# Finer-grained stores of the prompt attention output to DRAM at the end of the attention block

A Trainium2 kernel in raw Bass, reviewed for correctness before it was run.

## The reference

~~~python
import math
import jax
import jax.numpy as jnp
from jax import lax
import numpy as np
D_MODEL = 1024
BATCH = 1
SEQ = 1024
DEPTH = 1
DEC_BATCH = 8
DEC_SEQ = 1
PAST_LEN = 4096
PAGE_SIZE = 128
N_META = 16
SSD_HEADS = 8
SSD_HEAD_DIM = 64
SSD_WIDTH = SSD_HEADS * SSD_HEAD_DIM
SSD_GROUPS = 2
D_STATE = 64
CONV_W = 4
CONV_DIM = SSD_WIDTH + 2 * SSD_GROUPS * D_STATE
SSD_CHUNK = 128
MLA_HEADS = 8
QK_NOPE = 64
QK_ROPE = 32
QK_DIM = QK_NOPE + QK_ROPE
V_DIM = 64
MLA_WIDTH = MLA_HEADS * V_DIM
Q_LORA = 384
KV_LORA = 256
ROPE_THETA = 10000.0
Q_BLOCK = 128
ATTN_SCALE = QK_DIM ** -0.5
D_FF = -(-8 * D_MODEL // (3 * 256)) * 256
EPS = 1e-6
IN_COLS = SSD_WIDTH + CONV_DIM + SSD_HEADS + Q_LORA + KV_LORA + QK_ROPE
IN_SPLITS = (SSD_WIDTH, SSD_WIDTH + CONV_DIM, SSD_WIDTH + CONV_DIM + SSD_HEADS,
             SSD_WIDTH + CONV_DIM + SSD_HEADS + Q_LORA, IN_COLS - QK_ROPE)
kernel_name = 'hybrid_ssd_mla_meta_decoder_step'
def rmsnorm(x, g):
    xf = x.astype(jnp.float32)
    r = lax.rsqrt(jnp.mean(xf * xf, axis=-1, keepdims=True) + EPS)
    return (xf * r * g.astype(jnp.float32)).astype(x.dtype)
def rope_angles(pos):
    inv = ROPE_THETA ** (-jnp.arange(QK_ROPE // 2, dtype=jnp.float32) * (2.0 / QK_ROPE))
    ang = pos.astype(jnp.float32)[:, None] * inv[None, :]
    return jnp.cos(ang), jnp.sin(ang)
def apply_rope(x, cos, sin):
    xf = x.astype(jnp.float32)
    x1, x2 = xf[..., :QK_ROPE // 2], xf[..., QK_ROPE // 2:]
    return jnp.concatenate([x1 * cos - x2 * sin, x1 * sin + x2 * cos], axis=-1).astype(x.dtype)
def head_gain(g_nope, g_rope):
    return jnp.concatenate([g_nope, g_rope, g_rope], axis=-1)
def project(x, g, w):
    return jnp.split(rmsnorm(x, g) @ w, IN_SPLITS, axis=-1)
def causal_conv(xpad, w, b):
    L = xpad.shape[1] - (CONV_W - 1)
    out = b
    for k in range(CONV_W):
        out = out + xpad[:, k:k + L] * w[k]
    return out
def ssd_scan(x, dt, A, Bm, Cm, h0, chunk):
    b, l, h, p = x.shape
    n = Bm.shape[-1]
    c = l // chunk
    rep = h // Bm.shape[2]
    Bh = jnp.repeat(Bm.astype(jnp.float32), rep, axis=2).reshape(b, c, chunk, h, n)
    Ch = jnp.repeat(Cm.astype(jnp.float32), rep, axis=2).reshape(b, c, chunk, h, n)
    xf = x.astype(jnp.float32).reshape(b, c, chunk, h, p)
    dtc = dt.reshape(b, c, chunk, h)
    acs = jnp.cumsum(dtc * A, axis=2)
    seg = acs[:, :, :, None, :] - acs[:, :, None, :, :]
    causal = jnp.tril(jnp.ones((chunk, chunk), dtype=bool))[None, None, :, :, None]
    Lmat = jnp.exp(jnp.where(causal, seg, -jnp.inf))
    scores = jnp.einsum('bcihn,bcjhn->bcijh', Ch, Bh) * Lmat * dtc[:, :, None, :, :]
    y_diag = jnp.einsum('bcijh,bcjhp->bcihp', scores, xf)
    decay = jnp.exp(acs[:, :, -1:, :] - acs)
    states = jnp.einsum('bcjhn,bcjh,bcjhp->bchpn', Bh, decay * dtc, xf)
    chunk_decay = jnp.exp(acs[:, :, -1, :])
    def step(hc, inp):
        st, dec = inp
        return hc * dec[:, :, None, None] + st, hc
    h_final, h_in = lax.scan(step, h0.astype(jnp.float32),
                             (jnp.transpose(states, (1, 0, 2, 3, 4)), jnp.transpose(chunk_decay, (1, 0, 2))))
    h_in = jnp.transpose(h_in, (1, 0, 2, 3, 4))
    y_off = jnp.einsum('bcihn,bchpn,bcih->bcihp', Ch, h_in, jnp.exp(acs))
    return (y_diag + y_off).reshape(b, l, h, p), h_final
def ssd_branch(z, xpad, dt_raw, h0, segments, conv_w, conv_b, dt_bias, a_log, d_skip, norm_g):
    xa = jax.nn.silu(causal_conv(xpad, conv_w, conv_b))
    b, t = xa.shape[:2]
    gn = SSD_GROUPS * D_STATE
    xs = xa[..., :SSD_WIDTH].reshape(b, t, SSD_HEADS, SSD_HEAD_DIM)
    Bm = xa[..., SSD_WIDTH:SSD_WIDTH + gn].reshape(b, t, SSD_GROUPS, D_STATE)
    Cm = xa[..., SSD_WIDTH + gn:].reshape(b, t, SSD_GROUPS, D_STATE)
    dt = jax.nn.softplus(dt_raw.astype(jnp.float32) + dt_bias.astype(jnp.float32))
    A = -jnp.exp(a_log.astype(jnp.float32))
    ys = []
    h = h0.astype(jnp.float32)
    start = 0
    for length, chunk in segments:
        sl = slice(start, start + length)
        y, h = ssd_scan(xs[:, sl], dt[:, sl], A, Bm[:, sl], Cm[:, sl], h, chunk)
        ys.append(y)
        start += length
    y = jnp.concatenate(ys, axis=1)
    y = y + d_skip.astype(jnp.float32)[:, None] * xs.astype(jnp.float32)
    y = y.reshape(b, t, SSD_WIDTH) * jax.nn.silu(z.astype(jnp.float32))
    yg = y.reshape(b, t, SSD_GROUPS, SSD_WIDTH // SSD_GROUPS)
    yg = yg * lax.rsqrt(jnp.mean(yg * yg, axis=-1, keepdims=True) + EPS)
    out = (yg.reshape(b, t, SSD_WIDTH) * norm_g.astype(jnp.float32)).astype(z.dtype)
    return out, h, xpad[:, -(CONV_W - 1):]
def mla_queries(c_q, g_qn, w_uq, cos, sin, gq):
    b, t = c_q.shape[:2]
    q = (rmsnorm(c_q, g_qn) @ w_uq).reshape(b, t, MLA_HEADS, QK_DIM)
    q = jnp.concatenate([q[..., :QK_NOPE], apply_rope(q[..., QK_NOPE:], cos, sin)], axis=-1)
    return rmsnorm(q, gq)
def mla_keys_values(lat, kr, w_ukv, gk):
    b, t = lat.shape[:2]
    kv = (lat @ w_ukv).reshape(b, t, MLA_HEADS, QK_NOPE + V_DIM)
    kr_h = jnp.broadcast_to(kr[:, :, None, :], (b, t, MLA_HEADS, QK_ROPE)).astype(kv.dtype)
    k = jnp.concatenate([kv[..., :QK_NOPE], kr_h], axis=-1)
    return rmsnorm(k, gk), kv[..., QK_NOPE:]
def block_causal_attention(q, k, v):
    b, t, h, _ = q.shape
    nb = -(-t // Q_BLOCK)
    tp = nb * Q_BLOCK
    pad = ((0, 0), (0, tp - t), (0, 0), (0, 0))
    qp, kp, vp = jnp.pad(q, pad), jnp.pad(k, pad), jnp.pad(v, pad)
    kpos = jnp.arange(tp)
    def blk(start):
        qb = lax.dynamic_slice_in_dim(qp, start, Q_BLOCK, axis=1)
        s = jnp.einsum('bqhd,bkhd->bhqk', qb, kp).astype(jnp.float32) * ATTN_SCALE
        qpos = start + jnp.arange(Q_BLOCK)
        s = jnp.where(kpos[None, :] <= qpos[:, None], s, -jnp.inf)
        p = jax.nn.softmax(s, axis=-1)
        return jnp.einsum('bhqk,bkhd->bqhd', p.astype(vp.dtype), vp)
    o = lax.map(blk, jnp.arange(nb) * Q_BLOCK)
    return jnp.transpose(o, (1, 0, 2, 3, 4)).reshape(b, tp, h, V_DIM)[:, :t]
def paged_attention(q, k_new, v_new, lat_pool, kr_pool, layer, page_table, w_ukv, gk):
    b, s, h, _ = q.shape
    qf = q.astype(jnp.float32)
    def update(carry, k, v, mask):
        m, l, acc = carry
        sc = jnp.einsum('bshd,bkhd->bhsk', qf, k.astype(jnp.float32)) * ATTN_SCALE
        if mask is not None:
            sc = jnp.where(mask, sc, -jnp.inf)
        m_new = jnp.maximum(m, jnp.max(sc, axis=-1))
        p = jnp.exp(sc - m_new[..., None])
        corr = jnp.exp(m - m_new)
        acc = acc * corr[..., None] + jnp.einsum('bhsk,bkhd->bhsd', p, v.astype(jnp.float32))
        return m_new, l * corr + jnp.sum(p, axis=-1), acc
    def page_step(carry, pids):
        k, v = mla_keys_values(lat_pool[layer, pids], kr_pool[layer, pids], w_ukv, gk)
        return update(carry, k, v, None), None
    init = (jnp.full((b, h, s), -jnp.inf, jnp.float32), jnp.zeros((b, h, s), jnp.float32),
            jnp.zeros((b, h, s, V_DIM), jnp.float32))
    carry, _ = lax.scan(page_step, init, page_table.T)
    causal = jnp.tril(jnp.ones((s, s), dtype=bool))[None, None]
    m, l, acc = update(carry, k_new, v_new, causal)
    o = acc / l[..., None]
    return jnp.transpose(o, (0, 2, 1, 3)).astype(q.dtype)
def finish_layer(x, ssd_out, att, mla_out_g, w_out, ffn_norm_g, w_gate, w_up, w_down):
    b, t = x.shape[:2]
    mla_out = rmsnorm(att.reshape(b, t, MLA_WIDTH), mla_out_g)
    h = x + jnp.concatenate([ssd_out, mla_out], axis=-1) @ w_out
    n = rmsnorm(h, ffn_norm_g)
    return h + (jax.nn.silu(n @ w_gate) * (n @ w_up)) @ w_down
def setup_inputs(seed: int = 0) -> dict:
    key = jax.random.key(seed)
    ks = jax.random.split(key, 32)
    def nrm(i, shape, scale):
        return jax.random.normal(ks[i], shape, jnp.float32) * scale
    def gain(i, shape):
        return 1.0 + nrm(i, shape, 0.02)
    L = DEPTH
    n_pages = PAST_LEN // PAGE_SIZE
    n_used = DEC_BATCH * n_pages
    n_pool = n_used + max(1, n_used // 4)
    page_table = jax.random.permutation(ks[0], n_pool)[:n_used].reshape(DEC_BATCH, n_pages).astype(jnp.int32)
    dt0 = jnp.exp(jax.random.uniform(ks[1], (L, SSD_HEADS), jnp.float32,
                                     minval=math.log(1e-3), maxval=math.log(1e-1)))
    dt_bias = dt0 + jnp.log(-jnp.expm1(-dt0))
    a_log = jnp.log(jax.random.uniform(ks[2], (L, SSD_HEADS), jnp.float32, minval=1.0, maxval=16.0))
    mix = SSD_WIDTH + MLA_WIDTH
    return {
        'x_prompt': nrm(3, (BATCH, SEQ, D_MODEL), 1.0),
        'x_sample': nrm(4, (DEC_BATCH, DEC_SEQ, D_MODEL), 1.0),
        'cache_kv_latent': nrm(5, (L, n_pool, PAGE_SIZE, KV_LORA), 1.0),
        'cache_k_rope': nrm(6, (L, n_pool, PAGE_SIZE, QK_ROPE), 1.0),
        'state_conv': nrm(7, (L, DEC_BATCH, CONV_W - 1, CONV_DIM), 1.0),
        'state_ssm': nrm(8, (L, DEC_BATCH, SSD_HEADS, SSD_HEAD_DIM, D_STATE), 0.1),
        'page_table': page_table,
        'meta_tokens': nrm(9, (N_META, D_MODEL), 1.0),
        'attn_norm_g': gain(10, (L, D_MODEL)),
        'w_in': nrm(11, (L, D_MODEL, IN_COLS), D_MODEL ** -0.5),
        'conv_w': nrm(12, (L, CONV_W, CONV_DIM), CONV_W ** -0.5),
        'conv_b': nrm(13, (L, CONV_DIM), 0.02),
        'dt_bias': dt_bias,
        'a_log': a_log,
        'd_skip': gain(14, (L, SSD_HEADS)),
        'ssd_norm_g': gain(15, (L, SSD_WIDTH)),
        'q_norm_g': gain(16, (L, Q_LORA)),
        'w_uq': nrm(17, (L, Q_LORA, MLA_HEADS * QK_DIM), Q_LORA ** -0.5),
        'kv_norm_g': gain(18, (L, KV_LORA)),
        'w_ukv': nrm(19, (L, KV_LORA, MLA_HEADS * (QK_NOPE + V_DIM)), KV_LORA ** -0.5),
        'q_head_g_nope': gain(20, (L, QK_NOPE)),
        'q_head_g_rope': gain(21, (L, QK_ROPE // 2)),
        'k_head_g_nope': gain(22, (L, QK_NOPE)),
        'k_head_g_rope': gain(23, (L, QK_ROPE // 2)),
        'mla_out_g': gain(24, (L, MLA_WIDTH)),
        'w_out': nrm(25, (L, mix, D_MODEL), mix ** -0.5),
        'ffn_norm_g': gain(26, (L, D_MODEL)),
        'w_gate': nrm(27, (L, D_MODEL, D_FF), D_MODEL ** -0.5),
        'w_up': nrm(28, (L, D_MODEL, D_FF), D_MODEL ** -0.5),
        'w_down': nrm(29, (L, D_FF, D_MODEL), D_FF ** -0.5),
    }
def reference(x_prompt, x_sample, cache_kv_latent, cache_k_rope, state_conv, state_ssm, page_table,
              meta_tokens, attn_norm_g, w_in, conv_w, conv_b, dt_bias, a_log, d_skip, ssd_norm_g,
              q_norm_g, w_uq, kv_norm_g, w_ukv, q_head_g_nope, q_head_g_rope, k_head_g_nope,
              k_head_g_rope, mla_out_g, w_out, ffn_norm_g, w_gate, w_up, w_down):
    b = x_prompt.shape[0]
    hp = jnp.concatenate([jnp.broadcast_to(meta_tokens[None].astype(x_prompt.dtype), (b, N_META, D_MODEL)),
                          x_prompt], axis=1)
    hs = x_sample
    t = hp.shape[1]
    s = hs.shape[1]
    past = page_table.shape[1] * cache_kv_latent.shape[2]
    cos_p, sin_p = rope_angles(jnp.arange(t))
    cos_s, sin_s = rope_angles(past + jnp.arange(s))
    lat_p_l, kr_p_l, conv_p_l, ssm_p_l = [], [], [], []
    lat_s_l, kr_s_l, conv_s_l, ssm_s_l = [], [], [], []
    for l in range(DEPTH):
        gq = head_gain(q_head_g_nope[l], q_head_g_rope[l])
        gk = head_gain(k_head_g_nope[l], k_head_g_rope[l])
        ssd_w = (conv_w[l], conv_b[l], dt_bias[l], a_log[l], d_skip[l], ssd_norm_g[l])
        ffn_w = (mla_out_g[l], w_out[l], ffn_norm_g[l], w_gate[l], w_up[l], w_down[l])
        z, xbc, dt_raw, c_q, c_kv, kr_raw = project(hp, attn_norm_g[l], w_in[l])
        xpad = jnp.concatenate([jnp.zeros((b, CONV_W - 1, CONV_DIM), xbc.dtype), xbc], axis=1)
        h0 = jnp.zeros((b, SSD_HEADS, SSD_HEAD_DIM, D_STATE), jnp.float32)
        ssd_p, h_p, conv_p = ssd_branch(z, xpad, dt_raw, h0, ((N_META, N_META), (t - N_META, SSD_CHUNK)), *ssd_w)
        lat_p = rmsnorm(c_kv, kv_norm_g[l])
        kr_p = apply_rope(kr_raw, cos_p[None], sin_p[None])
        q = mla_queries(c_q, q_norm_g[l], w_uq[l], cos_p[None, :, None], sin_p[None, :, None], gq)
        k, v = mla_keys_values(lat_p, kr_p, w_ukv[l], gk)
        att_p = block_causal_attention(q, k, v)
        hp = finish_layer(hp, ssd_p, att_p, *ffn_w)
        z, xbc, dt_raw, c_q, c_kv, kr_raw = project(hs, attn_norm_g[l], w_in[l])
        xpad = jnp.concatenate([state_conv[l].astype(xbc.dtype), xbc], axis=1)
        ssd_s, h_s, conv_s = ssd_branch(z, xpad, dt_raw, state_ssm[l], ((s, s),), *ssd_w)
        lat_s = rmsnorm(c_kv, kv_norm_g[l])
        kr_s = apply_rope(kr_raw, cos_s[None], sin_s[None])
        q = mla_queries(c_q, q_norm_g[l], w_uq[l], cos_s[None, :, None], sin_s[None, :, None], gq)
        k, v = mla_keys_values(lat_s, kr_s, w_ukv[l], gk)
        att_s = paged_attention(q, k, v, cache_kv_latent, cache_k_rope, l, page_table, w_ukv[l], gk)
        hs = finish_layer(hs, ssd_s, att_s, *ffn_w)
        lat_p_l.append(lat_p)
        kr_p_l.append(kr_p)
        conv_p_l.append(conv_p)
        ssm_p_l.append(h_p.astype(x_prompt.dtype))
        lat_s_l.append(lat_s)
        kr_s_l.append(kr_s)
        conv_s_l.append(conv_s)
        ssm_s_l.append(h_s.astype(state_ssm.dtype))
    y_prompt = hp[:, N_META:]
    y_sample = hs
    return (y_prompt, y_sample,
            jnp.stack(lat_p_l), jnp.stack(kr_p_l), jnp.stack(conv_p_l), jnp.stack(ssm_p_l),
            jnp.stack(lat_s_l), jnp.stack(kr_s_l), jnp.stack(conv_s_l), jnp.stack(ssm_s_l))
_drawn_inputs = setup_inputs
def setup_inputs(seed=0):
    import zlib
    import numpy as np
    out = dict(_drawn_inputs(seed))
    spreads = {}
    factors = {'d_skip': 5.622,
     'ssd_norm_g': 4.692,
     'q_norm_g': 5.393,
     'kv_norm_g': 2.828,
     'q_head_g_nope': 5.968,
     'q_head_g_rope': 8.0,
     'k_head_g_nope': 7.156,
     'k_head_g_rope': 8.0,
     'mla_out_g': 5.331,
     'ffn_norm_g': 5.0}
    for name, (base, spread) in spreads.items():
        noise = np.random.default_rng([zlib.crc32(name.encode()), seed]).standard_normal(out[name].shape)
        drawn = base * np.exp(spread * noise) if base else spread * noise
        out[name] = jnp.asarray(drawn.astype(out[name].dtype))
    for name, factor in factors.items():
        out[name] = (out[name] * factor).astype(out[name].dtype)
    return out
~~~

## The kernel before

This version passed the check below.

Parts that the change does not touch are left out, as marked.

~~~python
import math
from contextlib import ExitStack
import concourse.bass as bass
from concourse import mybir
F32 = mybir.dt.float32
F32R = mybir.dt.float32r
I32 = mybir.dt.int32
ALU = mybir.AluOpType
ACT = mybir.ActivationFunctionType
AXX = mybir.AxisListType.X
RMAX = bass.bass_isa.ReduceOp.max
ds = bass.ds
P = 128
D = 1024
KD = D // P
META = 16
SEQ = 1024
T = META + SEQ
NS = 8
TOK = T + NS
NT = SEQ // P
ODD = META + NS
SH, SP_, SN, SG = 8, 64, 64, 2
SW = SH * SP_
CONV = SW + 2 * SG * SN
CT = CONV // P
H, NOPE, ROPE, VD = 8, 64, 32, 64
HALF = ROPE // 2
QK = NOPE + ROPE
QL, KL = 384, 256
FF = 2816
IN = SW + CONV + SH + QL + KL + ROPE
C_XBC, C_DT, C_KV = SW, SW + CONV, SW + CONV + SH + QL
N_DQ, N_KV = SH + QL, KL + ROPE
PAGE, NPG = 128, 32
LATW = KL + ROPE
EPS = 1e-6
SCALE = QK ** -0.5
NEG = -1e30
KM = (SW + H * VD) // P
N_SMALLS = 15
CW0 = 3 * 8
N_TAPS = CW0 + 5
N_ODD_STORES = 7
POOL_TWO, ACT_TWO, DVE_TWO = 16, 2, 24
# ... lines 46 to 70 left out
def tiles_block(nc, a, s, regions, loads):
    ctx = ExitStack()
    sb = lambda name, shape: ctx.enter_context(nc.sbuf_tensor("t_" + name, shape, F32))
    sems = []
    def sem(name):
        sems.append(nc.alloc_semaphore("t_" + name))
        return sems[-1]
    ps = ctx.enter_context(nc.psum_tensor("t_ps", [P, 8, 512], F32))
# ... lines 79 to 158 left out
    S = {n: sem(n) for n in names}
# ... lines 160 to 178 left out
    def _(sp):
# ... lines 180 to 274 left out
        for b2 in range(2):
            for g in range(SG):
                h0 = g * 4 + b2 * 2
                sp.dma_start(a["ssm_prompt"][0, 0, h0:h0 + 2, :, :].rearrange("h p n -> (h p) n"),
                             stout[:, b2, g * SN:(g + 1) * SN]).then_inc(last_stored, 16)
        sp.wait_ge(stored["odd"], 16 * N_ODD_STORES)
    @block.gpsimd
    def _(pool):
# ... lines 283 to 285 left out
        def norm_x(t):
            R = rows(t)
# ... lines 288 to 319 left out
        def iteration(t, p, ahead):
            R = rows(t)
            C = META if R == ODD else P
# ... lines 323 to 372 left out
    def _(act):
# ... lines 374 to 377 left out
        def square_x(t, c, p):
            R = rows(t)
# ... lines 380 to 386 left out
        def copy_xT(t):
            R = rows(t)
# ... lines 389 to 392 left out
        def copy_xbc(t, p):
            R = rows(t)
# ... lines 395 to 402 left out
        def copy_rest(t, p):
            R = rows(t)
# ... lines 405 to 408 left out
        def exp_conv(t):
            R = rows(t)
# ... lines 411 to 433 left out
        def iteration(t, c, p, ahead, after_it):
            R = rows(t)
            C = META if R == ODD else P
# ... lines 437 to 511 left out
    def _(dve):
# ... lines 513 to 515 left out
        def norm_x(t, p):
            R = rows(t)
# ... lines 518 to 529 left out
        def convolve(t, p):
            R = rows(t)
            odd = R == ODD
            C = META if odd else P
# ... lines 534 to 555 left out
        def iteration(t, p, ahead, after_it):
            R = rows(t)
            odd = R == ODD
            C = META if odd else P
# ... lines 560 to 622 left out
            dve.wait_ge(S["last_exp"], t + 1)
            half = [slice(0, SN), slice(SN, P)]
            for g in range(SG):
                ins = dve.tensor_tensor(out=by_head(state[half[g], :], SP_), in0=by_head(state[half[g], :], SP_),
# ... lines 627 to 661 left out
    def _(pe):
        def product(dst, lhsT, rhs, name):
            for n, (l, r) in enumerate(zip(lhsT, rhs)):
                ins = pe.matmul(dst, l, r, start=(n == 0), stop=(n == len(lhsT) - 1))
            if name:
                out(ins, name)
# ... lines 668 to 671 left out
        def turn_x(t, p):
            R = rows(t)
# ... lines 674 to 678 left out
        def project_xbc(t, j, cts, before):
            R = rows(t)
# ... lines 681 to 689 left out
        def project_bcz(t):
            R = rows(t)
            project_xbc(t, 1, range(4, 6), "xbc_copied1")
            product(ps[0:R, 0, :], [xT[:, kd, 0:R] for kd in range(KD)], [w_in[:, kd, 0:SW] for kd in range(KD)], "z_ready")
        def project_rest(t):
            R = rows(t)
# ... lines 696 to 700 left out
        def iteration(t, p, ahead, after_it):
            R = rows(t)
            C = META if R == ODD else P
# ... lines 704 to 807 left out
GP = 4
NG = NPG // GP
class Regions:
# ... lines 811 to 814 left out
    def arena(self, ctx, name, size):
        ctx.enter_context(self.nc.sbuf_tensor("r_" + name, [P, size], F32))
        return Arena(self.nc, self.nc.sbuf_base - 4 * size, size)
    def add(self, nc, ctx):
# ... lines 819 to 821 left out
        sb = lambda name, shape: ctx.enter_context(nc.sbuf_tensor("r_" + name, shape, F32))
# ... lines 823 to 836 left out
class QkvLoads:
    EARLY = 4
    def __init__(self, nc, ctx, s, regions):
# ... lines 840 to 843 left out
        sem = lambda name: ctx.enter_context(nc.semaphore(name))
# ... lines 845 to 851 left out
    def load(self, sp, t):
        cols = slice(t * P, min(T, (t + 1) * P))
        n = cols.stop - cols.start
        done = self.loaded[self.load_of[t]]
        sp.dma_start(self.k[:, :, cols], self.s["kT"][:, :, cols].rearrange("h d t -> d h t")).then_inc(done, 16)
        sp.dma_start(self.q[:, :, cols], self.s["qT"][:, :, cols].rearrange("h d t -> d h t")).then_inc(done, 16)
        sp.dma_start(self.v[0:n, self.slot(t), :], self.s["v"][cols, :]).then_inc(done, 16)
class OutWeights:
    def __init__(self, nc, ctx, regions):
        sem = lambda name: ctx.enter_context(nc.semaphore("w_" + name))
# ... lines 862 to 870 left out
    def load_rows(self, sp, s, i, t):
        R, row, att_row = (NS, T, SEQ) if t == 0 else (P, (t - 1) * P + META, (t - 1) * P)
        sp.dma_start(self.ys[i % 2][0:R, :], s["ys"][row:row + R, :]).then_inc(self.rows_loaded[i % 2], 16)
        sp.dma_start(self.at[i % 2][0:R, :], s["att"][att_row:att_row + R, :]).then_inc(self.rows_loaded[i % 2], 16)
    def high(self, act, k):
        act.activation(self.hi[:, k, :], self.raw[:, k, :], ACT.Copy).then_inc(self.hi_done, 1)
# ... lines 877 to 883 left out
class Pages:
    def __init__(self, nc, ctx, a, s, regions):
        sb = lambda name, shape, dt=F32: ctx.enter_context(nc.sbuf_tensor("p_" + name, shape, dt))
        sem = lambda name: ctx.enter_context(nc.semaphore("p_" + name))
        self.a, self.s = a, s
        self.ids = sb("ids", [1, NS * NPG], I32)
        self.latn = [region.views()(f"p_latn{i}", [P, NPG, KL]) for i, region in enumerate((regions.w_hi, regions.n_hi))]
        self.krn = [sb(f"krn{i}", [P, NPG, ROPE]) for i in range(2)]
        self.wk = sb("wk", [P, 2, H * NOPE])
        self.ident = sb("ident", [P, P])
        self.qn = sb("qn", [NOPE, H, NS])
        self.qr = sb("qr", [P, H, NS])
        self.ids_loaded, self.w_loaded = sem("ids_loaded"), sem("w_loaded")
        self.lat_loaded = [[sem(f"lat_loaded{i}{g}") for g in range(NG)] for i in range(2)]
    def load_ids_and_weights(self, sp):
        sp.dma_start(self.ids[:, :], self.a["page_table"].rearrange("b n -> (b n)").unsqueeze(0)).then_inc(self.ids_loaded, 16)
        ukv = self.a["w_ukv"][0].rearrange("(c p) (h x) -> p c h x", p=P, x=NOPE + VD)
        for c in range(2):
            sp.dma_start(by_head(self.wk[:, c, :], NOPE), ukv[:, c, :, 0:NOPE]).then_inc(self.w_loaded, 16)
        sp.dma_start(self.qn[:, :, :], self.s["qT"][:, 0:NOPE, T:TOK].rearrange("h d b -> d h b")).then_inc(self.w_loaded, 16)
        for j in range(GP):
            sp.dma_start(self.qr[j * ROPE:(j + 1) * ROPE, :, :],
                         self.s["qT"][:, NOPE:QK, T:TOK].rearrange("h d b -> d h b")).then_inc(self.w_loaded, 16)
        sp.wait_ge(self.ids_loaded, 16)
    def load(self, sp, b, p):
        for pg in range(NPG):
            with sp.register(f"page{b}_{pg}") as reg:
                sp.reg_load(reg, self.ids[0:1, ds(b * NPG + pg, 1)])
                page = sp.snap(reg, min_val=0, max_val=self.a["cache_kv_latent"].shape[1] - 1)
                for dst, src in ((self.latn, "cache_kv_latent"), (self.krn, "cache_k_rope")):
                    sp.dma_start(dst[p][:, pg, :],
                                 self.a[src][0, ds(page, 1), :, :].rearrange("o t d -> (o t) d")).then_inc(
                                     self.lat_loaded[p][pg // GP], 16)
def attention_block(nc, s, pages, regions, qkv):
    ctx = ExitStack()
    sb = lambda name, shape, dt=F32: ctx.enter_context(nc.sbuf_tensor("a_" + name, shape, dt))
    sems = []
    def sem(name):
        sems.append(nc.alloc_semaphore("a_" + name))
        return sems[-1]
    HT = 4
    QT = 32
    units = []
    for t in range(NT):
        nh = {0: 8, 1: 4, 2: 2, 3: 2}.get(t, 1)
        units += [(t, list(range(h, h + nh))) for h in range(0, H, nh)]
    for u, at in enumerate((39, 43)):
        units.insert(at, (NT, list(range(u * HT, (u + 1) * HT))))
    K = len(units)
    first_unit = [min(n for n in range(K) if units[n][0] == t) for t in range(NT)]
    last_unit = [max(n for n in range(K) if units[n][0] == t) for t in range(NT)]
    tails = [n for n in range(K) if units[n][0] == NT]
    assert all(n % 2 == 1 for n in tails)
    jobs = []
    for t in range(NT):
        own = [n for n in range(K) if units[n][0] == t]
        step = 1 if len(units[own[0]][1]) > 1 else 2
        jobs += [own[i:i + step] for i in range(0, len(own), step)]
    ending = {job[-1]: j for j, job in enumerate(jobs)}
    BACK = 5
    done_order = sorted([(job[-1] + BACK, job[-1]) for job in jobs] + [(n + 3, n) for n in tails])
    ps = ctx.enter_context(nc.psum_tensor("a_ps", [P, 8, 512], F32))
    flat = ps[:, :, :].rearrange("p b c -> p (b c)")
    q, k, v = qkv.q, qkv.k, qkv.v
    prob = [sb(f"prob{i}", [P, T]) for i in range(2)]
    pt = [[sb(f"pt{i}{j}", [P, 4, P]) for j in range(3)] for i in range(2)]
    at_rows = regions.rows.views()
    oT = [at_rows(f"a_oT{i}", [P, H // 2, P]) for i in range(4)]
    ptl = sb("ptl", [META, P])
    mx = [sb(f"mx{i}", [P, H]) for i in range(4)]
    nmx = [sb(f"nmx{i}", [P, H]) for i in range(4)]
    lsum = [sb(f"lsum{t}", [P, H]) for t in range(NT)]
    ltail = sb("ltail", [P, H // HT])
    att = sb("att", [P, NT, H * VD])
    atail = sb("atail", [P, H // HT, VD])
    mask = sb("mask", [P, P])
    tmask = sb("tmask", [P, META])
    ident = pages.ident
    loaded, load_of, loads = qkv.loaded, qkv.load_of, qkv.counts
    consts, scores_ready, max_ready, exp_done = [
        sem(n) for n in ("consts", "scores_ready", "max_ready", "exp_done")]
    turned = [sem("turned_for_dve"), sem("turned_for_act")]
    copied = [sem("copied_by_dve"), sem("copied_by_act")]
    o_ready, att_done, att_stored = sem("o_ready"), sem("att_done"), sem("att_stored")
    oT_copied, back_ready = sem("oT_copied"), sem("back_ready")
    dve_steps = Steps(sem("dve_steps"), "attention dve")
    pool_steps = Steps(consts, "attention constants")
    block = ctx.enter_context(nc.Block())
    O_BANK, BACK_BANK = 2, 5
    def heads_of(j):
        return [h for n in jobs[j] for h in units[n][1]]
    def pt_slot(n):
        if is_tail(n):
            return 2
        return [job.index(n) for job in jobs if n in job][0]
    def places(n):
        t, heads = units[n]
        W = (t + 1) * P
        per = max(1, 512 // W)
        return [1536 * (n % 2) + (i // per) * 512 + (i % per) * W for i in range(len(heads))], W
    def blocks_of(n):
        t, heads = units[n]
        blocks = [(i, h, b) for i, h in enumerate(heads) for b in range(t + 1)]
        half = (len(blocks) + 1) // 2
        return blocks[:half], blocks[half:]
    def outputs(n):
        return [m for _, m in done_order].index(n) + 1
    def outputs_before(n):
        return sum(job[-1] < n for job in jobs) + sum(m < n for m in tails)
    def first_turns(n):
        return n + 1 + sum(m < n for m in tails)
    def is_tail(n):
        return units[n][0] == NT
    @block.sync
    def _(sp):
        for t in range(qkv.EARLY, NT + 1):
            if t == NT - 1:
                for name in ("qT", "kT", "v"):
                    sp.wait_ge(qkv.stored[name], 16 * (NT + 2))
            qkv.load(sp, t)
        pages.load_ids_and_weights(sp)
        pages.load(sp, 0, 0)
        sp.wait_ge(qkv.last_stored, 16 * 7)
        sp.wait_ge(qkv.stored["ys"], 16 * (NT + 1))
        for name in ("lat", "kr"):
            sp.wait_ge(qkv.stored[name], 16 * (NT + 2))
        pages.load(sp, 1, 1)
        for t in range(NT):
            lo = META if t == 0 else 0
            sp.wait_ge(att_done, outputs(last_unit[t]))
            sp.dma_start(s["att"][t * P + lo - META:(t + 1) * P - META, :], att[lo:P, t, :]).then_inc(att_stored, 16)
        for u in range(H // HT):
            sp.wait_ge(att_done, outputs(tails[u]))
            for j in range(HT):
                h = u * HT + j
                sp.dma_start(s["att"][SEQ - META:SEQ, h * VD:(h + 1) * VD],
                             atail[j * QT + QT - META:(j + 1) * QT, u, :]).then_inc(att_stored, 16)
        sp.wait_ge(att_stored, 16 * (NT + H))
    @block.gpsimd
    def _(pool):
        pool_steps(pool, pool.memset(ident[:, :], 0.0))
        pool_steps(pool, pool.affine_select(out=ident[:, :], in_=ident[:, :], compare_op=ALU.not_equal, fill=1.0,
                                            base=0, pattern=[[-1, P]], channel_multiplier=1))
        pool_steps(pool, pool.memset(mask[:, :], 0.0))
        pool_steps(pool, pool.affine_select(out=mask[:, :], in_=mask[:, :], compare_op=ALU.is_ge, fill=NEG,
                                            base=0, pattern=[[-1, P]], channel_multiplier=1))
        pool_steps(pool, pool.memset(tmask[:, :], 0.0))
        for j in range(HT):
            own = slice(j * QT, (j + 1) * QT)
            ins = pool.affine_select(out=tmask[own, :], in_=tmask[own, :], compare_op=ALU.is_ge, fill=NEG,
                                     base=META - QT, pattern=[[-1, META]], channel_multiplier=1)
        ins.then_inc(consts, 1)
    @block.vector
    def _(dve):
        def maximum(n):
            m = mx[n % 4]
            dve.wait_ge(scores_ready, n + 1)
            if not is_tail(n):
                nh = len(units[n][1])
                at, W = places(n)
                if nh == 2:
                    src = ps[:, 3 * (n % 2):3 * (n % 2) + 2, 0:W]
                else:
                    src = flat[:, at[0]:at[0] + nh * W].rearrange("p (h w) -> p h w", h=nh)
                own = src[:, :, W - P:W]
                dve_steps(dve, dve.tensor_tensor(out=own, in0=own, in1=bc(mask[:, :], nh, 1), op=ALU.add))
            else:
                nh = 1
                lo = 1536 * (n % 2)
                own = flat[:, lo + SEQ:lo + T]
                dve_steps(dve, dve.tensor_tensor(out=own, in0=own, in1=tmask[:, :], op=ALU.add))
                src = flat[:, lo:lo + T].rearrange("p (h w) -> p h w", h=1)
            dve_steps(dve, dve.tensor_reduce(m[:, 0:nh], src, AXX, ALU.max))
            dve.tensor_scalar(nmx[n % 4][:, 0:nh], m[:, 0:nh], -SCALE, None, ALU.mult).then_inc(max_ready, 1)
        def copy_first(n):
            dve.wait_ge(turned[0], first_turns(n))
            w = len(blocks_of(n)[0]) * P if not is_tail(n) else 4 * P
            dve.tensor_copy(pt[0][pt_slot(n)][:, :, :].rearrange("p b r -> p (b r)")[:, 0:w], ps[:, 6, 0:w]).then_inc(copied[0], 1)
        def copy_last(n):
            dve.wait_ge(turned[0], first_turns(n) + 1)
            dve.tensor_copy(ptl[:, :], ps[0:META, 6, 0:P]).then_inc(copied[0], 1)
        def finish(j):
            t, heads = units[jobs[j][0]][0], heads_of(j)
            l = lsum[t][:, heads[0]:heads[0] + len(heads)]
            dve_steps(dve, dve.reciprocal(l, l))
            dve.wait_ge(back_ready, j + 1)
            cols = slice(heads[0] * VD, (heads[-1] + 1) * VD)
            dve.tensor_tensor(out=by_head(att[:, t, cols], VD), in0=by_head(ps[:, BACK_BANK, 0:len(heads) * VD], VD),
                              in1=bc(l, VD, 2), op=ALU.mult).then_inc(att_done, 1)
        def finish_tail(n):
            u = tails.index(n)
            l = ltail[:, u:u + 1]
            dve_steps(dve, dve.reciprocal(l, l))
            dve.wait_ge(o_ready, outputs_before(n) + 1)
            dve.tensor_scalar(atail[:, u, :], ps[:, O_BANK, 0:VD], l, None, ALU.mult).then_inc(att_done, 1)
        dve.wait_ge(consts, 6)
        for n in range(K + BACK):
            if 2 <= n < K + 2:
                copy_first(n - 2)
            if n - 3 in tails:
                finish_tail(n - 3)
            if n - BACK in ending:
                finish(ending[n - BACK])
            if n < K:
                maximum(n)
            if n - 2 in tails:
                copy_last(n - 2)
    @block.scalar
    def _(act):
        def exps(n):
            act.wait_ge(max_ready, n + 1)
            if not is_tail(n):
                t, heads = units[n]
                at, W = places(n)
                for i, h in enumerate(heads):
                    ins = act.activation(prob[n % 2][:, i * W:(i + 1) * W], flat[:, at[i]:at[i] + W], ACT.Exp,
                                         bias=nmx[n % 4][:, i:i + 1], scale=SCALE, accum_out=lsum[t][:, h:h + 1])
            else:
                u, lo = tails.index(n), 1536 * (n % 2)
                ins = act.activation(prob[n % 2][:, :], flat[:, lo:lo + T], ACT.Exp, bias=nmx[n % 4][:, 0:1], scale=SCALE,
                                     accum_out=ltail[:, u:u + 1])
            ins.then_inc(exp_done, 1)
        def copy_second(n):
            act.wait_ge(turned[1], n + 1)
            w = len(blocks_of(n)[1]) * P if not is_tail(n) else 4 * P
            act.activation(pt[1][pt_slot(n)][:, :, :].rearrange("p b r -> p (b r)")[:, 0:w], ps[:, 7, 0:w], ACT.Copy).then_inc(copied[1], 1)
        def keep_turned_output(j):
            w = len(heads_of(j)) // 2
            act.wait_ge(o_ready, outputs_before(jobs[j][-1]) + 1)
            if j >= 4:
                act.wait_ge(back_ready, j - 3)
            act.activation(oT[j % 4][:, 0:w, :], ps[:, O_BANK, 0:w * P].rearrange("p (w r) -> p w r", r=P),
                           ACT.Copy).then_inc(oT_copied, 1)
        for n in range(K + 3):
            if n - 3 in ending:
                keep_turned_output(ending[n - 3])
            if 2 <= n < K + 2:
                copy_second(n - 2)
            if n < K:
                exps(n)
    @block.tensor
    def _(pe):
        def scores(n):
            if n >= 2:
                pe.wait_ge(exp_done, n - 1)
            if not is_tail(n):
                t, heads = units[n]
                at, W = places(n)
                if n == first_unit[t]:
                    pe.wait_ge(loaded[load_of[t]], loads[load_of[t]])
                for i, h in enumerate(heads):
                    for c in range(0, W, 512):
                        w = min(512, W - c)
                        ins = pe.matmul(flat[:, at[i] + c:at[i] + c + w], q[:, h, t * P:(t + 1) * P], k[:, h, c:c + w],
                                  start=True, stop=True)
            else:
                u = tails.index(n)
                lo = 1536 * (n % 2)
                pe.wait_ge(loaded[load_of[NT]], loads[load_of[NT]])
                backs = [job[-1] for job in jobs if job[-1] + BACK <= n]
                pe.wait_ge(att_done, outputs(backs[-1]))
                for c in range(0, T, 512):
                    w = min(512, T - c)
                    for j in range(HT):
                        h = u * HT + j
                        ins = pe.matmul(flat[j * QT:(j + 1) * QT, lo + c:lo + c + w], q[:, h, T - QT:T], k[:, h, c:c + w],
                                        start=True, stop=True)
            ins.then_inc(scores_ready, 1)
        def turn(n):
            pe.wait_ge(exp_done, n + 1)
            for g in range(2):
                if n >= 1:
                    pe.wait_ge(copied[g], first_turns(n) - 1 if g == 0 else n)
                if not is_tail(n):
                    t = units[n][0]
                    cols = [(i * (t + 1) + b) * P for i, h, b in blocks_of(n)[g]]
                else:
                    cols = [(g * 4 + b) * P for b in range(4)]
                for c, lo in enumerate(cols):
                    ins = pe.transpose(ps[:, 6 + g, c * P:(c + 1) * P], prob[n % 2][:, lo:lo + P], ident[:, :])
                ins.then_inc(turned[g], 1)
        def values(j):
            if j >= 1:
                pe.wait_ge(oT_copied, j)
            for m in tails:
                if m + 2 < jobs[j][-1] + 2 and (j == 0 or jobs[j - 1][-1] < m):
                    pe.wait_ge(att_done, outputs(m))
            for w in range(len(heads_of(j)) // 2):
                pair = heads_of(j)[2 * w:2 * w + 2]
                blocks = {h: [] for h in pair}
                for n in jobs[j]:
                    for g in range(2):
                        for c, (i, h, b) in enumerate(blocks_of(n)[g]):
                            if h in pair:
                                blocks[h].append((n, g, c))
                t = units[jobs[j][0]][0]
                for b in range(t + 1):
                    for i, h in enumerate(pair):
# ... lines 1182 to 1188 left out
        def back(j):
            pe.wait_ge(oT_copied, j + 1)
            if j >= 1:
                pe.wait_ge(att_done, outputs(jobs[j - 1][-1]))
            for w in range(len(heads_of(j)) // 2):
                ins = pe.transpose(ps[:, BACK_BANK, w * P:(w + 1) * P], oT[j % 4][:, w, :], ident[:, :])
            ins.then_inc(back_ready, 1)
        def tail_values(n):
            u = tails.index(n)
            pe.wait_ge(oT_copied, sum(job[-1] < n for job in jobs))
            def weigh(b, w, src):
                for i in range(HT):
                    h = u * HT + i
                    ins = pe.matmul(ps[i * QT:(i + 1) * QT, O_BANK, 0:VD], src[0:w, i * QT:(i + 1) * QT],
                                    v[0:w, qkv.slot(b), h * VD:(h + 1) * VD], start=(b == 0), stop=(b == NT))
# ... lines 1204 to 1227 left out
class Decode:
    def __init__(self, nc, ctx, a, s, pages, regions):
        sem = lambda name: ctx.enter_context(nc.semaphore("s_" + name))
# ... lines 1231 to 1252 left out
    f2_done mxT_ready mxd_ready mxa_ready f3_done prob_ready lp_ready o_ready ol_copied oT_ready oT_copied up_ready
    merge_in merge_exp att_done
    dec_done xd_done u_done h1_done hc_done sy_done y_gated y_squared y_rstd y_normed m_saved""".split()
        self.S = {n: sem(n) for n in names}
# ... lines 1257 to 1261 left out
    M_, L_, SNEW, MT, A_, E_, LT, RL, AR, ER = range(10)
    N_NEW = 2 + 3 + 6
# ... lines 1264 to 1281 left out
    def store(self, sp):
        sp.wait_ge(self.S["att_done"], 1)
        sp.dma_start(self.s["att"][SEQ:SEQ + NS, :], self.oup[:, :]).then_inc(self.stored, 16)
    def rstd(self, act, b, p):
        act.wait_ge(self.S["ssq_done"], b + 1)
# ... lines 1287 to 1348 left out
    def merge(self, dve):
# ... lines 1350 to 1362 left out
        steps(dve, dve.tensor_tensor(out=by_head(self.oup[:, :], VD), in0=by_head(self.ps[0:NS, 7, :], VD),
                                     in1=bc(row(self.AR), VD, 2), op=ALU.mult))
        self.out(dve.tensor_tensor(out=self.oup[:, :], in0=self.oup[:, :], in1=self.v1[:, :], op=ALU.add), "att_done")
    def scores_back(self, pe, b, g):
        gg = self.group_of(b, g)
# ... lines 1368 to 1399 left out
def samples_block(nc, a, s, pages, regions, weights, d):
    ctx = ExitStack()
    sb = lambda name, shape, dt=F32: ctx.enter_context(nc.sbuf_tensor("s_b_" + name, shape, dt))
    sem = lambda name: ctx.enter_context(nc.semaphore("s_" + name))
    HP = d.HP
    BH = NS * SH
# ... lines 1406 to 1422 left out
    at_state = regions.w_lo.views()
    h0, u0 = at_state("s_b_h0", [BH, SP_, SN]), at_state("s_b_u0", [BH, SP_, SN])
    xb, Bs, Cs = sb("xb", [BH, SP_]), sb("Bs", [BH, SN]), sb("Cs", [BH, SN])
    xd = sb("xd", [BH, SP_])
# ... lines 1427 to 1432 left out
    N_W, N_SSD = 3 + GP, 1 + 1 + 8 + 2 + 8 + 1
# ... lines 1434 to 1439 left out
    def _(sp):
        ukv = a["w_ukv"][0].rearrange("(c p) (h x) -> p c h x", p=P, x=NOPE + VD)
        sp.dma_start(h0[:, :, :], a["state_ssm"][0].rearrange("b h p n -> (b h) p n")).then_inc(ssd_loaded, 16)
        sp.dma_start(xb[:, :], s["s_x"].rearrange("b (h p) -> (b h) p", p=SP_)).then_inc(ssd_loaded, 16)
        for r in range(4):
# ... lines 1445 to 1478 left out
    def _(act):
# ... lines 1480 to 1484 left out
        HIGH_AFTER = {(6, 1): 2, (7, 1): 5}
# ... lines 1486 to 1519 left out
        for j in range(GP):
            own = slice(j * ROPE, (j + 1) * ROPE)
            ins = act.activation(qabs[own, 2 + j, :, 0:H], qr[own, :, :].rearrange("p h b -> p b h"), ACT.Copy)
        out(ins, "qrope_copied")
# ... lines 1524 to 1542 left out
    def _(pool):
# ... lines 1544 to 1580 left out
        for g in range(NG):
# ... lines 1582 to 1586 left out
            if g in (1, 2):
                half = slice((g - 1) * SP_ // 2, g * SP_ // 2)
                out(pool.tensor_tensor(out=u0[:, half, :], in0=bc(xd[:, half], SN, 2), in1=bc(Bs[:, :], SP_ // 2, 1),
                                       op=ALU.mult), "u_done")
            if g in (5, 6):
                half = slice((g - 5) * SP_ // 2, (g - 4) * SP_ // 2)
                pool.wait_ge(S["h1_done"], 1)
                out(pool.tensor_tensor(out=u0[:, half, :], in0=h0[:, half, :], in1=bc(Cs[:, :], SP_ // 2, 1), op=ALU.mult),
                    "hc_done")
        pool.dma_start(a["ssm_sample"][0].rearrange("b h p n -> (b h) p n"), h0[:, :, :]).then_inc(y_stored, 16)
        for i in range(3):
            for p, b in ((1, i * 2 + 1), (0, i * 2 + 2)):
# ... lines 1599 to 1613 left out
    def _(dve):
# ... lines 1615 to 1663 left out
        for g in range(NG):
            slot(0, 0, g, True, False)
            if g == 4:
                dve.wait_ge(S["u_done"], 2)
                dve.wait_ge(S["dec_done"], 1)
                out(dve.scalar_tensor_tensor(out=h0[:, :, :], in0=h0[:, :, :], scalar=dec[:, 0:1], in1=u0[:, :, :],
                                             op0=ALU.mult, op1=ALU.add), "h1_done")
            if g == 7:
# ... lines 1672 to 1776 left out
class UpWeights:
    def __init__(self, nc, ctx, regions):
        sem = lambda name: ctx.enter_context(nc.semaphore("u_" + name))
# ... lines 1780 to 1796 left out
def mixing_block(nc, a, s, h, nT_hi, nT_lo, up, regions, weights, d):
    ctx = ExitStack()
    sb = lambda name, shape, dt=F32: ctx.enter_context(nc.sbuf_tensor("m_" + name, shape, dt))
    sem = lambda name: ctx.enter_context(nc.semaphore("m_" + name))
    ps = d.ps
    AW = H * VD
    LAST = NT
# ... lines 1804 to 1817 left out
    S = {x: sem(x) for x in names}
# ... lines 1819 to 1848 left out
    def _(pool):
# ... lines 1850 to 1855 left out
        def low_parts(i):
            R = rows(i)
# ... lines 1858 to 1876 left out
    def _(act):
        def att_square(i):
            R = rows(i)
# ... lines 1880 to 1884 left out
        def high_parts(i):
            R = rows(i)
# ... lines 1887 to 1895 left out
        for i in range(NT + 1):
            R = rows(i)
# ... lines 1898 to 1917 left out
    def _(dve):
        def scale_att(i):
            R = rows(i)
            dve.wait_ge(S["at_rstd"], i + 1)
            out(dve.tensor_scalar(at[i % 2][0:R, :], at[i % 2][0:R, :], st_at[i % 2][0:R, 1:2], None, ALU.mult), "at_normed")
        def keep_mix(i, j):
            R = rows(i)
# ... lines 1925 to 1929 left out
        def residual(i):
            R = rows(i)
# ... lines 1932 to 1936 left out
        def normed(i):
            R = rows(i)
# ... lines 1939 to 1993 left out
    def _(pe):
        def turn_ssd(i):
            R = rows(i)
# ... lines 1997 to 2001 left out
        def turn_att(i):
            R = rows(i)
# ... lines 2004 to 2008 left out
        def turn_norms(i):
            R = rows(i)
# ... lines 2011 to 2017 left out
        def between(i, k):
# ... lines 2019 to 2031 left out
            if i == 2 and k == 3:
                pe.wait_ge(d.S["att_done"], 1)
                turn_norms(0)
            if i == 2 and k == 5 or i > 2 and k == 4:
                turn_norms(i - 1)
        def project(i):
            R = rows(i)
            after(pe, "h_done", i - 1)
            for k in range(KM):
# ... lines 2041 to 2045 left out
                for c in range(2):
                    cols = slice(c * 512, (c + 1) * 512)
                    for m, w in ((mix_hi, weights.hi), (mix_hi, weights.lo), (mix_lo, weights.hi)):
                        ins = pe.matmul(ps[0:R, 2 + 2 * (i % 2) + c, :], m[i % 2][:, k, 0:R], w[:, k, cols],
                                        start=(k == 0 and w is weights.hi and m is mix_hi),
                                        stop=(k == KM - 1 and m is mix_lo))
# ... lines 2052 to 2058 left out
def ffn_block(nc, a, ps, h, nT_hi, nT_lo, up, regions):
    ctx = ExitStack()
    sb = lambda name, shape, dt=F32: ctx.enter_context(nc.sbuf_tensor("f_" + name, shape, dt))
    sem = lambda name: ctx.enter_context(nc.semaphore("f_" + name))
    KF = FF // P
    PARTS = KF // 2
    COLS = SEQ + NS
    NC = 3
    W = COLS // NC
    TILES = NT + 1
# ... lines 2069 to 2076 left out
    CG = 32
# ... lines 2078 to 2086 left out
    S = {x: sem(x) for x in names}
# ... lines 2088 to 2130 left out
    def _(pool):
# ... lines 2132 to 2134 left out
        def part(i, q):
            for fi in range(2):
# ... lines 2137 to 2143 left out
                for c in range(NC):
                    cols = slice(c * W, (c + 1) * W)
                    pool.wait_ge(S["hid_hi_done"], f * NC + c + 1)
                    out(pool.tensor_tensor(out=hid_lo[q][:, fi, cols], in0=e[c][:, :], in1=hid_hi[q][:, fi, cols].bitcast(F32),
                                           op=ALU.subtract), "hid_lo_done")
        pool.memset(start[:, 0:1], 0.0).then_inc(S["h_added"], 1)
# ... lines 2150 to 2165 left out
    def _(act):
# ... lines 2167 to 2172 left out
        def part(i, q):
            for fi in range(2):
# ... lines 2175 to 2177 left out
                for c in range(NC):
                    cols = slice(c * W, (c + 1) * W)
                    act.wait_ge(S["gate_ready"], f * NC + c + 1)
                    if not (known(f) and f == 0):
# ... lines 2182 to 2190 left out
                    act.wait_ge(S["v_ready"], f * NC + c + 1)
                    out(act.activation(hid_hi[q][:, fi, cols], e[c][:, :], ACT.Copy), "hid_hi_done")
        up.high(act, 0, 0, 1)
        act.wait_ge(S["s_by_dve"], 1)
# ... lines 2195 to 2199 left out
    def _(dve):
        def add_down(i, q):
            for t in range(TILES):
                R = NS if t == 0 else P
# ... lines 2204 to 2247 left out
    def _(pe):
        def hidden(f, fi):
            for c in range(NC):
                cols = slice(c * W, (c + 1) * W)
                bank = 2 * ((fi + c) % 2)
                if not (known(f) and f * NC + c < 2):
# ... lines 2254 to 2261 left out
                for j, name in enumerate(("gate_ready", "up_ready")):
                    if c == 0:
                        pe.wait_ge(up.lo_done, f * 2 + j + 1)
                    for k in range(KD):
                        for w, x in ((gu_hi, nT_hi), (gu_hi, nT_lo), (gu_lo, nT_hi)):
                            ins = pe.matmul(ps[:, bank + j, 0:W], w[fi][:, j, k, :], x[:, k, cols],
                                            start=(k == 0 and w is gu_hi and x is nT_hi), stop=(k == KD - 1 and w is gu_lo))
                    out(ins, name)
        def down(i, q):
# ... lines 2271 to 2281 left out
            for t in range(1, TILES):
# ... lines 2283 to 2289 left out
                for c in range(2):
                    cols = slice(c * 512, (c + 1) * 512)
                    for fi in range(2):
                        for x, w in ((hid_hi, wd_hi), (hid_hi, wd_lo), (hid_lo, wd_hi)):
                            ins = pe.matmul(ps[0:R, bank + c, :], x[q][:, fi, col:col + R], w[:, fi, cols],
                                            start=(fi == 0 and w is wd_hi and x is hid_hi), stop=(fi == 1 and x is hid_lo))
                out(ins, "down_ready")
# ... lines 2297 to 2304 left out
def program(nc, a):
    d = lambda name, shape: nc.dram_tensor(name, shape, F32, kind="Internal").ap()
    s = {
        "ys": d("s_ys", (TOK, SW)), "v": d("s_v", (TOK, SW)), "qT": d("s_qT", (H, QK, TOK)), "kT": d("s_kT", (H, QK, TOK)),
        "s_z": d("s_z", (NS, SW)), "s_x": d("s_x", (NS, SW)), "s_bc": d("s_bc", (NS, 2 * P)),
        "att": d("s_att", (SEQ + NS, H * VD)), "s_dt": d("s_dt", (NS, SH)), "s_dta": d("s_dta", (NS, SH)), "s_y": d("s_y", (NS, SW)), "s_q": d("s_q", (NS, H, QK)), "s_k": d("s_k", (NS, H, QK)),
    }
    with nc.allow_non_contiguous_dma(reason="small vectors into columns"):
        with ExitStack() as kept, ExitStack() as both:
# ... lines 2314 to 2318 left out
            with ExitStack() as early:
# ... lines 2320 to 2322 left out
                ps = kept.enter_context(nc.psum_tensor("sm_ps", [P, 8, 512], F32))
# ... lines 2324 to 2326 left out
            h = kept.enter_context(nc.sbuf_tensor("h", [P, NT + 1, D], F32))
# ... lines 2328 to 2333 left out
_OUTS = [
# ... lines 2335 to 2347 left out
def kernel(**inputs):
# ... lines 2349 to 2355 left out
    for n, v in arrays.items():
        a[n[3:]] = nc.dram_tensor(n, v.shape, mybir.dt.from_np(v.dtype), kind="ExternalInput").ap()
    for n, shape in _OUTS:
        a[n] = nc.dram_tensor("out_" + n, shape, F32, kind="ExternalOutput").ap()
# ... lines 2360 to 2363 left out
~~~

## The change

The attention block used to store the last 128-row tile in one DMA after its last head was finished. The change splits that tile's store by pair of heads: each pair goes to DRAM as soon as its job is done, and the two tail stores are interleaved at the points where their units finish. Only the last pair's small store should then remain after the final vector instruction. The closing wait on `att_stored` is raised to match the larger number of DMAs.

~~~diff
--- before.py
+++ after.py
@@ -1007,19 +1007,30 @@
         sp.wait_ge(qkv.stored["ys"], 16 * (NT + 1))
         for name in ("lat", "kr"):
             sp.wait_ge(qkv.stored[name], 16 * (NT + 2))
         pages.load(sp, 1, 1)
-        for t in range(NT):
+        def store_heads(t, h0, h1):
             lo = META if t == 0 else 0
-            sp.wait_ge(att_done, outputs(last_unit[t]))
-            sp.dma_start(s["att"][t * P + lo - META:(t + 1) * P - META, :], att[lo:P, t, :]).then_inc(att_stored, 16)
-        for u in range(H // HT):
+            cols = slice(h0 * VD, h1 * VD)
+            sp.dma_start(s["att"][t * P + lo - META:(t + 1) * P - META, cols], att[lo:P, t, cols]).then_inc(att_stored, 16)
+        def store_tail(u):
             sp.wait_ge(att_done, outputs(tails[u]))
             for j in range(HT):
                 h = u * HT + j
                 sp.dma_start(s["att"][SEQ - META:SEQ, h * VD:(h + 1) * VD],
                              atail[j * QT + QT - META:(j + 1) * QT, u, :]).then_inc(att_stored, 16)
-        sp.wait_ge(att_stored, 16 * (NT + H))
+        for t in range(NT - 1):
+            sp.wait_ge(att_done, outputs(last_unit[t]))
+            store_heads(t, 0, H)
+        store_tail(0)
+        pairs = [job for job in jobs if units[job[0]][0] == NT - 1]
+        for job in pairs[:-1]:
+            sp.wait_ge(att_done, outputs(job[-1]))
+            store_heads(NT - 1, units[job[0]][1][0], units[job[-1]][1][0] + 1)
+        store_tail(1)
+        sp.wait_ge(att_done, outputs(pairs[-1][-1]))
+        store_heads(NT - 1, units[pairs[-1][0]][1][0], H)
+        sp.wait_ge(att_stored, 16 * (NT - 1 + len(pairs) + H))
     @block.gpsimd
     def _(pool):
         pool_steps(pool, pool.memset(ident[:, :], 0.0))
         pool_steps(pool, pool.affine_select(out=ident[:, :], in_=ident[:, :], compare_op=ALU.not_equal, fill=1.0,
~~~

## The check

The check is the build for the chip, then a run in the instruction-level simulator with its race detector on. The run must end, and the outputs must be finite and agree with the reference within bounds. The ways it can end:

A. it passes
B. a data race: two accesses to the same memory (SBUF, PSUM or DRAM) that nothing orders, a PSUM bank conflict among them
C. a semaphore race: a wait that different increments can meet, or an increment or clear that is not ordered with a wait and can change what the wait sees
D. deadlock or hang: instructions wait on each other for ever, whether the build finds the cycle, the simulator stops, or the run times out
E. NaN or inf turns up in an output or on the way
F. wrong values: finite, but they differ from the reference by more than the check allows
G. a read of memory that was never written or still holds another tile's data, or an access out of bounds
H. the build refuses the kernel: no space, an operand or instruction that the hardware rules do not allow, or a check of the builder such as low-precision accumulation
I. the chip stops the program with an error

## The review, before the run

**Units and jobs.** Tiles 0 to 7 give 1, 2, 4, 4, 8, 8, 8 and 8 units. After the two inserts, K = 45 and the tails are units 39 and 43. Tile 7 owns units 35, 36, 37, 38, 40, 41, 42, 44 (heads 0 to 7), so `pairs` is [35,36], [37,38], [40,41], [42,44]. There are 23 earlier jobs, so these are jobs 23 to 26.

**Closed: column ranges.** The slices are heads 0–2, 2–4, 4–6 and 6–8. They cover the 512 columns once, for DRAM rows 880 to 1007. The tail stores cover rows 1008 to 1023. Rows of tiles 0 to 6 are unchanged.

**Closed: store count.** There are 7 whole tiles, 4 pairs and 8 tail DMAs, 19 in all. The last wait is `16 * (NT - 1 + len(pairs) + H)` = 16·19. No intermediate value of `att_stored` is waited on.

**Closed: deadlock.** SP only waits on `att_done`, which reaches 29 (27 jobs and 2 tails). No other engine's wait in the visible attention code depends on these stores. `store_tail(0)` waits for 25 before the loop waits for 24, which is harmless.

**Closed: shapes.** Both sides of each pair store are 128 rows by 128 contiguous floats.

**Doubtful: what each `att_done` value means.** `outputs(n)` is the position in `done_order`, a sort of `(job[-1] + BACK, job[-1])` and `(n + 3, n)`. Its end is:

- (41,36) is 24
- (42,39) is 25
- (43,38) is 26
- (46,41) is 27
- (46,43) is 28
- (49,44) is 29

Job [40,41] and tail 43 tie at trip 46. The sort breaks the tie by unit number, so it puts 41 first.

The vector engine does the opposite within a trip. `if n - 3 in tails: finish_tail(n - 3)` stands before `if n - BACK in ending: finish(ending[n - BACK])`. At n = 46 it runs `finish_tail(43)` and then `finish(25)`. The 27th increment therefore belongs to tail 43, and job [40,41] makes the 28th.

The new code does `sp.wait_ge(att_done, outputs(job[-1]))` with job [40,41], which waits for 27. It then issues `store_heads(NT - 1, 4, 6)`, reading `att[:, 7, 256:384]`. Those columns are written by the `tensor_tensor` in `finish(25)`. That instruction comes after the increment SP waited on, behind a `reciprocal` and `dve.wait_ge(back_ready, j + 1)`. Nothing else orders that write before the DMA read. SP's other waits so far (24, 25, 26) are earlier still, and the wait for 28 in `store_tail(1)` comes after the DMA has been issued.

**Why the old version was safe.** Tile 7 was stored after `outputs(44)` = 29. Tail 1 waits for 28, by which time both members of the tie are done. The only visible earlier use of `outputs(41)` is in `back(26)`, before BACK_BANK is overwritten. There `values(26)` has already waited for `outputs(43)` = 28, assuming the elided PE loop keeps values ahead of back. So the mislabelled 27 never mattered until SP depended on it.

**Other pairs.** Value 24 is job 36, 26 is job 38 and 29 is job 44. Trips 41, 43 and 49 hold no other finish, so these labels are right. Tail 39 at trip 42 has no tie, because 37 ends no job.

**Semaphore race.** All increments of `att_done` come from the vector engine in program order, so value 27 always has one source. The wait is deterministic, but on the wrong producer.

**Wrong values or NaN.** The DMA may carry stale bytes of heads 4 and 5, finite or NaN depending on what held that SBUF before. The race detector should object to the unordered read and write whichever lands first.

The place that deserves least trust is the wait for job [40,41] in the `pairs[:-1]` loop.

Chances: A 4%, B 87%, C 2%, D 1%, E 1%, F 2%, G 2%, H 1%, I 0%.

Forecast: B

## The result

The version failed with a data race.

~~~text
RaceCondition: Single-core race (core 0)
WRITE(a_att) without proper synchronization with prior op READ(a_att) that updates a_att_stored to 224, but this WRITE only waited on a_att_stored >= 0 since its last clear or decrement (9 increments before that are not counted). The prior op is SDMA packets on HWDGE queue of SP (qSPDynamicHW) engines 0,1,2,3,4,5,6,7,8,9,10,11,12,13,14,15 (#284 on engine 0).
Prior Instruction I-3529 :  SP DMACopy wait:S[a_att_done]>=27 out=[dt.float32@s_att_set+450816:[[512, 128], [1, 128]]] in=[dt.float32@a_att_set+3840:[[4096, 128], [1, 128]]] queue=qSPDynamicHW mode=Copy oob_is_err=True cce_op=AluOpType.bypass single_packet=False ant_dge_precooked=True  update:S[a_att_stored]+=16
Current Instruction I-4044 : DVE TensorTensor wait:S[a_back_ready]>=26 out=[dt.float32@a_att_set+3840:[[4096, 128], [1, 128]]] in=[dt.float32@a_ps_set+2560:[[4096, 128], [1, 128]], dt.float32@a_lsum7_set+4:[[8, 128], [1, 2], [0, 64]]] op=AluOpType.mult  update:S[a_att_done]++1
~~~

## The repair

A later version passed the same check. Against the failing version:

~~~diff
--- before.py
+++ after.py
@@ -935,19 +935,19 @@
     tails = [n for n in range(K) if units[n][0] == NT]
     assert all(n % 2 == 1 for n in tails)
     jobs = []
     for t in range(NT):
         own = [n for n in range(K) if units[n][0] == t]
         step = 1 if len(units[own[0]][1]) > 1 else 2
         jobs += [own[i:i + step] for i in range(0, len(own), step)]
     ending = {job[-1]: j for j, job in enumerate(jobs)}
     BACK = 5
-    done_order = sorted([(job[-1] + BACK, job[-1]) for job in jobs] + [(n + 3, n) for n in tails])
+    done_order = sorted([(job[-1] + BACK, 1, job[-1]) for job in jobs] + [(n + 3, 0, n) for n in tails])
     ps = ctx.enter_context(nc.psum_tensor("a_ps", [P, 8, 512], F32))
     flat = ps[:, :, :].rearrange("p b c -> p (b c)")
     q, k, v = qkv.q, qkv.k, qkv.v
     prob = [sb(f"prob{i}", [P, T]) for i in range(2)]
     pt = [[sb(f"pt{i}{j}", [P, 4, P]) for j in range(3)] for i in range(2)]
     at_rows = regions.rows.views()
     oT = [at_rows(f"a_oT{i}", [P, H // 2, P]) for i in range(4)]
     ptl = sb("ptl", [META, P])
     mx = [sb(f"mx{i}", [P, H]) for i in range(4)]
@@ -981,19 +981,19 @@
         W = (t + 1) * P
         per = max(1, 512 // W)
         return [1536 * (n % 2) + (i // per) * 512 + (i % per) * W for i in range(len(heads))], W
     def blocks_of(n):
         t, heads = units[n]
         blocks = [(i, h, b) for i, h in enumerate(heads) for b in range(t + 1)]
         half = (len(blocks) + 1) // 2
         return blocks[:half], blocks[half:]
     def outputs(n):
-        return [m for _, m in done_order].index(n) + 1
+        return [m for _, _, m in done_order].index(n) + 1
     def outputs_before(n):
         return sum(job[-1] < n for job in jobs) + sum(m < n for m in tails)
     def first_turns(n):
         return n + 1 + sum(m < n for m in tails)
     def is_tail(n):
         return units[n][0] == NT
     @block.sync
     def _(sp):
         for t in range(qkv.EARLY, NT + 1):
~~~

## Which parts matter

Each of these was run through the same check:

- only the part of the repair at lines 944 to 944 (from `done_order = sorted([(job[-1] + BACK, job[-1]) for job in jobs] + [(n `) of the failing version: was refused by the build ("ValueError: too many values to unpack (expected 2) /   line 2333, in program: attention_block(nc, s, pages, regions, qkv) /   line 997, in attention_block: @block.sync")
- only the part of the repair at lines 990 to 990 (from `return [m for _, m in done_order].index(n) + 1`) of the failing version: was refused by the build ("ValueError: not enough values to unpack (expected 3, got 2) /   line 2333, in program: attention_block(nc, s, pages, regions, qkv) /   line 997, in attention_block: @block.sync")

## Why

**The count.** `units` puts the tails at 39 and 43. Tile 7 owns units 35, 36, 37, 38, 40, 41, 42 and 44, and its jobs are 23 to 26. Job 25 is `[40,41]`, heads 4 and 5.

`outputs(n)` turns a unit into a value of `att_done` by its place in `done_order`. That list sorts pairs of trip and unit. A job finishes at its last unit plus `BACK`, so job 25 finishes at 41 + 5 = 46. A tail finishes at n + 3, so tail 43 finishes at 46 too. This is the only tie, since tail 39 falls on trip 42 and no job ends at unit 37. The sort breaks the tie by unit, which makes unit 41 number 27 and tail 43 number 28.

**The real order.** Within a vector-engine trip, `if n - 3 in tails:` stands before `if n - BACK in ending:`. At trip 46 the engine runs `finish_tail(43)` first and then `finish(25)`. Increment 27 is therefore the tail's and 28 is the job's.

**The failure.** The new loop waits on `outputs(job[-1])`, which is 27 for this job, and issues `store_heads(NT - 1, 4, 6)`. The tail's increment satisfies that wait. The write of those columns is still to come, behind a `reciprocal` and `dve.wait_ge(back_ready, j + 1)`.

The message agrees in every number:
- The DMA waits on `S[a_att_done]>=27`.
- It reads `a_att` at 3840 = 7·512 + 256, which is tile 7 from head 4.
- Its destination, 450816 = 880·512 + 256, is DRAM row 880 from column 256.
- It brings `att_stored` to 224 = 16·14: seven whole tiles, four DMAs of the first tail, two pairs and this one.
- The writer waits on `S[a_back_ready]>=26`, so it is `finish(25)`.
- It reads `ps` at 2560, which is bank 5, `BACK_BANK`.

The read was recorded as the earlier operation. The tool words the race as a write after an unfinished read, but the order that the kernel needs is write, then read.

**Why the label had done no harm.** The version before stored tile 7 only after `outputs(44)` = 29. Tail 1 was stored after 28, when both members of the tie are done. In the shown PE code, `back(26)` waits on `outputs(41)`, but `values(26)` waits on `outputs(43)`, then 28. The change made SP depend on the label 27 alone.

**The repair.** The line that cures it is the new `done_order`. The middle key is 0 for tails and 1 for jobs, so on equal trips the tail sorts first, as the vector engine runs them. Tail 43 becomes 27 and unit 41 becomes 28. SP's wait for job 25 is then met by the increment attached to the very `tensor_tensor` that writes the columns. The missing order is supplied, not hidden.

The relabelling keeps the other shown users right. `values(26)` now waits for 27, the tail's own increment, and `back(26)` for 28, the job's own.

The line in `outputs` only unpacks three fields instead of two. It carries no ordering, but the list cannot be read without it. The runs of the parts show this: each line alone was refused by the build with an unpacking `ValueError`. They do not separate the two lines' effects any further.

The column slices, the DMA count and the closing wait of 16·19 were not touched by the repair and have nothing to do with the fault. Waiting one count higher for this one job would also order the read (not run). It would leave the wrong label in `outputs`.

**Not settled.** No run shows which bytes the early DMA would have delivered, or whether the output comparison would have caught them.

## On a chip

Yes, it could do harm: nothing in the code holds the DMA until `finish(25)` has written heads 4 and 5 of tile 7, so rows 880 to 1007 of `s["att"]` can receive old SBUF bytes with no error raised. Whether the DMA wins on silicon depends on timing that no run shows; the Trainium skill's DMA page ("DMA: Bandwidth & Descriptors") puts a HWDGE first byte at about 0.6 µs and says that DMA engines do not wait on semaphores themselves, so only the issuing sequencer's wait, here on the wrong count, could protect the read.

## The review in hindsight

The forecast and the cause were both right, down to the value 27, the columns `att[:, 7, 256:384]` and the writer `finish(25)`.

The deciding step was to treat `outputs(n)` as a claim to be checked against the producer. The review wrote out the end of `done_order`, saw the tie "(46,41) is 27" and "(46,43) is 28", and then read the vector engine's trip body in code order: "At n = 46 it runs `finish_tail(43)` and then `finish(25)`." It also explained why the version before passed with the same wrong label, which answers the natural objection that `outputs` was already proven.

One point left as an assumption could have been nearly closed from the code shown. The review says "assuming the elided PE loop keeps values ahead of back". `back(j)` waits for `oT_copied` to reach j + 1, and that increment comes from `keep_turned_output(j)`, which first waits on `o_ready` for job j's output; the increments of `o_ready` themselves stand in lines left out. The forecast did not depend on it.

## What to carry to other kernels

When a wait's value is computed from a model of the producer's order, such as a sorted list, list the ties and compare each with the order in which the producer's code runs within one trip. A change that waits on finer steps of an existing counter can expose a wrong label that coarser waits had covered, so recheck every value that is newly waited on alone. One counter shared by two kinds of producer says only how many have finished; at a count short of the total, which one finished must be counted out from the producers' order, and that order has to be fixed.
